# A change to a kernel

A Trainium2 kernel in raw Bass. Each change is traced through the code before it is run; then its result is given, and at the end why.

## The inputs

From the reference program:

~~~python
D_MODEL = 2048
BATCH = 1
SEQ = 256
DEPTH = 1
N_BRANCH = 4
BRANCH_WIDTH = D_MODEL // 4
LRU_WIDTH = BRANCH_WIDTH
LRU_BLOCKS = 8
LRU_BLOCK_DIM = LRU_WIDTH // LRU_BLOCKS
LRU_CONV = 4
LRU_C = 8.0
POOL_WIDTH = BRANCH_WIDTH
POOL_WINDOWS = (2, 4, 8, 16)
POOL_GROUPS = 4
POOL_GROUP_DIM = POOL_WIDTH // POOL_GROUPS
SCONV_WIDTH = BRANCH_WIDTH
SCONV_K = 3
ATTN_HEADS = 8
HEAD_DIM = BRANCH_WIDTH // ATTN_HEADS
ATTN_WIDTH = ATTN_HEADS * HEAD_DIM
Q_BLOCK = 128
D_FF = 4 * D_MODEL
EPS = 1e-6
IN_SIZES = (LRU_WIDTH, POOL_WIDTH, 3 * SCONV_WIDTH, 3 * ATTN_WIDTH, ATTN_HEADS, N_BRANCH * D_MODEL)
N_IN = sum(IN_SIZES)
MIX_WIDTH = D_MODEL // 2
N_BRANCHES = 3
CHUNK = 128
GM_WIDTH = MIX_WIDTH
GM_GROUP_CH = 128
GM_GROUPS = GM_WIDTH // GM_GROUP_CH
S5_WIDTH = MIX_WIDTH
S5_GROUP_CH = 16
S5_GROUPS = S5_WIDTH // S5_GROUP_CH
S5_STATE = 64
DT_MIN = 1e-3
DT_MAX = 1e-1
SB_WIDTH = MIX_WIDTH
SB_HEAD_DIM = 128
SB_HEADS = SB_WIDTH // SB_HEAD_DIM
SB_BLOCK = 128
def setup_inputs(seed=0):
    out = dict(first_inputs(seed))
    for name, value in second_inputs(seed + 1).items():
        if name != "x":
            out[name + "_2"] = value
    return out
def setup_inputs(seed=0):
    import zlib
    import numpy as np
    out = dict(_drawn_inputs(seed))
    spreads = {}
    factors = {'lru_br': 32.478,
     'lru_bi': 22.932,
     'q_norm_g': 4.41,
     'k_norm_g': 4.533,
     'norm1_g_2': 2.731,
     'b_gate_2': 4.159,
     'gm_norm_g_2': 8.0,
     'gm_b_s_2': 3.024,
     's5_lambda_re_2': 64.0,
     's5_lambda_im_2': 64.0,
     's5_log_dt_2': 64.0,
     's5_b_re_2': 64.0,
     's5_b_im_2': 64.0,
     's5_c_re_2': 64.0,
     's5_c_im_2': 64.0,
     's5_b_glu_2': 64.0,
     'norm2_g_2': 5.715}
    for name, (base, spread) in spreads.items():
        noise = np.random.default_rng([zlib.crc32(name.encode()), seed]).standard_normal(out[name].shape)
        drawn = base * np.exp(spread * noise) if base else spread * noise
        out[name] = __import__('jax').numpy.asarray(drawn.astype(out[name].dtype))
    for name, factor in factors.items():
        out[name] = (out[name] * factor).astype(out[name].dtype)
    return out
~~~

## The kernel

This version passes the check below. Parts that the changes do not touch are left out, as marked.

~~~python
import concourse.bass as bass
from concourse import mybir
from contextlib import ExitStack
F32 = mybir.dt.float32
F32R = mybir.dt.float32r
ACT = mybir.ActivationFunctionType
ALU = mybir.AluOpType
AX = mybir.AxisListType.X
P = 128
T = 256
NT = T // P
D = 2048
KD = D // P
CH = 512
UK = 2
NCH = D // CH
FF = 8192
NF = FF // CH
RING = 4
EPS = 1e-6
SL = 1024
# ... lines 22 to 25 left out
        self.at = next(gen, None)
# ... lines 27 to 29 left out
def build(nc, A, out):
    with ExitStack() as ctx:
        def sb(name, shape, dt=F32):
            return ctx.enter_context(nc.sbuf_tensor(name, shape, dt))
        sems = {}
        def S(name):
            if name not in sems:
                sems[name] = ctx.enter_context(nc.semaphore(name))
            return sems[name]
        raw = sb("raw", [P, RING, UK * CH])
        whi = sb("whi", [P, RING, UK * CH], F32R)
        wlo = sb("wlo", [P, RING, UK * CH], F32R)
        XH = sb("XH", [P, KD, T], F32R)
        XL = sb("XL", [P, KD, T], F32R)
        NY = 24
        with nc.sbuf_tensor("Z", [P, 2 * NY * T], F32) as Z:
            pass
        Y = sb("Y", [P, 2 * NY * T], F32R)
        YH = Y[:, 0:NY * T].rearrange("p (k t) -> p k t", t=T)
        YL = Y[:, NY * T:2 * NY * T].rearrange("p (k t) -> p k t", t=T)
        with nc.sbuf_tensor("G", [P, 4 * SL], F32) as G:
            pass
        GR = sb("GR", [P, 4 * SL], F32R)
        NA = 14
        with nc.sbuf_tensor("W", [P, NA * SL], F32) as W:
# ... lines 55 to 67 left out
        banks = ctx.enter_context(nc.psum_tensor("banks", [P, 8, CH], F32))
        PA = [[banks[:, 2 * b + t, :] for t in range(NT)] for b in range(2)]
        PU = [banks[:, 4 + t, :] for t in range(NT)]
# ... lines 71 to 81 left out
        conv_w, conv_b, br, bi, lam = vA[:, 0:16], vA[:, 16:20], vA[:, 20:24], vA[:, 24:28], vA[:, 28:32]
# ... lines 83 to 93 left out
        def slot(t, i, n=1):
            return t[:, SL * i:SL * (i + n)]
        def ft(ap):
            return ap.rearrange("p (f t) -> p f t", t=T)
        def tok(ap, c=CH):
            return ap.rearrange("p (t c) -> p t c", c=c)
        X = tok(slot(W, 0, 4), D)
# ... lines 101 to 103 left out
        HB = [slot(W, 4 + i) for i in range(2)]
        B = 32
        M = tok(slot(W, 6, 4), D)
        TMP = [tok(slot(W, 10 + i)) for i in range(2)]
        ST = [tok(slot(W, i)) for i in range(2)]
        GT = [tok(slot(G, k)) for k in range(4)]
        def rows(name):
            return A[name][0].rearrange("(k p) n -> p k n", p=P)
# ... lines 112 to 139 left out
        blocks = (1, 2)
        u0, ts0, down0, find = {}, {}, {}, {}
        u = ts = 0
        counts = {"act": 0, "dve": 0}
        chunks = []
        for b in blocks:
# ... lines 146 to 152 left out
                    u += ch.nu
# ... lines 154 to 160 stand in the diff
        evict = {"act": S("acc_read_by_act"), "dve": S("acc_read_by_dve")}
        raw_in = [S(f"raw_in{i}") for i in range(RING)]
        hi_done, lo_done, used = S("whi_ready"), S("wlo_ready"), S("units_multiplied")
        ts_ready, ts_split = S("transposed"), S("transposes_split")
        NB = len(blocks)
        XS = [A["x"][0], A["x1"]]
# ... lines 167 to 173 stand in the diff
            return S(f"y{b}{k}_ready")
        QT1, KT1 = ft(slot(Z, 4)), ft(slot(Z, 5))
# ... lines 176 to 183 left out
        L_X, L_U, L_R, L_G, L_T, L_A = (ft(slot(W, i)) for i in (2, 3, 4, 5, 6, 7))
        P_X, P_P, P_Q = (ft(slot(W, i)) for i in (8, 9, 10))
# ... lines 186 to 259 left out
        def split_positions(b, ph):
            if ph == "a" and b == blocks[0]:
                return FIRST_SPLIT
            at = [p + 3 for p in pair_positions(b, ph)]
# ... lines 264 to 276 left out
        def x_chunk(b, ph, n):
            if ph == "m":
# ... lines 279 to 285 stand in the diff
            return ts0[b] + (16 if ph == "m" else 0)
        OUT_PARTS = [("dve", 1, 0, 0, SL), ("act", 1, 0, SL, D), ("dve", 2, 1, 0, 704), ("act", 2, 1, 1408, D), ("dve", 3, 1, 704, 1408)]
        LAST_TILES = [(2, 0), (3, 0), (2, 1), (3, 1)]
# ... lines 289 to 299 stand in the diff
                    if j == 0:
                        sp_.wait_ge(S("tables_saved"), 32 * S5_TILES // TG)
                    if j >= NTAB:
                        sp_.wait_ge(S("s5_state_ready"), j - NTAB + 1)
                    sp_.dma_start(TAB[j % NTAB], A["tables"][j]).then_inc(S(f"table_in{j % NTAB}"), 16)
# ... lines 305 to 309 left out
            for b in blocks:
                branch = Steps(tables() if b == 2 else iter(()))
                for ph in "ab":
                    for ch in plan[b, ph]:
                        for i in range(ch.nu):
# ... lines 315 to 319 left out
                            branch.upto(ch.u0 + i - u0[b, "a"])
                up = rows("w_mlp_up" if b == 1 else "w_mlp_in_2")
# ... lines 322 to 327 stand in the diff
                    for i in range(8):
                        n = i // 2
                        load(mlp_base(b, j), 8 + i, dn[:, bass.ds(j * 4 + UK * (i % 2), UK), CH * n:CH * n + CH])
# ... lines 331 to 336 stand in the diff
                sp_.wait_ge(S(f"{by}_scaled"), n)
                sp_.dma_start(out[0, P * t:P * t + P, lo_:hi_], XO[:, t, lo_:hi_]).then_inc(S("out_written"), 16)
            sp_.wait_ge(S("out_written"), 16 * len(OUT_PARTS))
        @block.gpsimd
        def _(pool):
            count = [0]
# ... lines 343 to 488 left out
        def _(act):
            st = {"hi": 0, "sq": 0, "norm": 0, "n": 0}
            def chain(ins):
                st["n"] += 1
                ins.then_inc(S("act_chain"), 1)
                act.wait_ge(S("act_chain"), st["n"])
# ... lines 495 to 504 stand in the diff
                    st["hi"] += 1
            def squares(n, need, junk=12):
                act.wait_ge(*need)
                if st["sq"]:
                    act.wait_ge(S("squares"), st["sq"])
                for t in range(NT):
                    a(slot(W, junk)[:, CH * t:CH * t + CH], X[:, t, CH * n:CH * n + CH], ACT.Square,
                      accum_out=sq[:, NCH * t + n:NCH * t + n + 1]).then_inc(S("squares"), 1)
                st["sq"] += NT
# ... lines 514 to 518 left out
            def norm(b, ph):
                at = [9, 10, 11, 12] if (b, ph) == (blocks[0], "a") else [3, 4, 5, 6] if ph == "a" else [-32 + 8 * n + 12 for n in range(3)] + [4]
# ... lines 521 to 652 left out
            def lru():
# ... lines 654 to 662 left out
                a(LE, LE, ACT.Exp, scale=-1.0).then_inc(S("z_exp"), 1)
# ... lines 664 to 666 left out
                a(CUM[0:8], PU[1][0:8, 0:T]).then_inc(S("forget_copied"), 1)
                for f in range(4):
# ... lines 669 to 688 stand in the diff
                    yield PMQ[h] + 2
# ... lines 690 to 699 left out
            def attn1():
                for i in range(2):
                    yield (17, 22)[i]
                    act.wait_ge(S("qk_ms"), i + 1)
                    a(r16, s16, ACT.Sqrt).then_inc(S("qk_root"), 1)
                yield 26
                act.wait_ge(S("stage_turned1"), 1)
# ... lines 707 to 719 stand in the diff
                    act.wait_ge(S("row_max"), h + 1)
# ... lines 721 to 724 left out
                    a(p_[:, P:3 * P], PU[0][:, P:3 * P], ACT.Exp, bias=mx[:, 1:2], accum_out=rsm[:, 1:2]).then_inc(S("p_exp"), 1)
# ... lines 726 to 826 left out
            def mlp(b):
# ... lines 828 to 839 left out
                def hidden_hi(j, to=0):
                    act.wait_ge(S("hidden_turned"), j + 1 + chunk0(b))
                    if not to:
                        act.wait_ge(used, mlp_base(b, j))
                    kt = KD + 4 * to
                    a(YH[:, kt:kt + 4, :], ft(HB[0])).then_inc(S("hidden_hi"), 1)
                def body(j):
# ... lines 847 to 850 left out
                    for i in range(4, 12):
                        hi(base, i)
# ... lines 853 to 858 stand in the diff
                moved(0, base, 0, 8, 2 * first_up(b))
                hi(base, 4)
                moved(0, base, 8, 8, 2 * first_up(b))
                for i in range(5, 7):
                    hi(base, i)
# ... lines 864 to 872 stand in the diff
                st["hi"] = mlp_base(b, NF - 1)
            def last_squares():
                b = blocks[-1]
# ... lines 876 to 882 stand in the diff
                        act.wait_ge(S("last_added"), i + 1)
                        act.wait_ge(S("squares"), st["sq"])
                        a(slot(W, 6)[:, CH * t:CH * t + CH], X[:, t, CH * n:CH * n + CH], ACT.Square,
                          accum_out=sq[:, NCH * t + n:NCH * t + n + 1]).then_inc(S("squares"), 1)
# ... lines 887 to 925 left out
        def _(dve):
            st = {"lo": 0, "norm": 0, "n": 0, "added": 0}
            tt, ts, stt = nc.vector.tensor_tensor, nc.vector.tensor_scalar, nc.vector.scalar_tensor_tensor
            def chain(ins):
                st["n"] += 1
                ins.then_inc(S("dve_chain"), 1)
                dve.wait_ge(S("dve_chain"), st["n"])
            def lo(base, i):
                dve.wait_ge(hi_done, base + (i + 1))
                tt(wlo[:, i % RING, :], raw[:, i % RING, :], whi[:, i % RING, :].bitcast(F32), ALU.subtract)\
                    .then_inc(lo_done, 1)
            def lo_upto(n):
                while st["lo"] < n:
                    lo(0, st["lo"])
                    st["lo"] += 1
            def mean_square():
                m = st["norm"]
                st["norm"] += 1
                dve.wait_ge(S("squares"), NT * NCH * (m + 1))
# ... lines 945 to 1037 left out
            def lru():
# ... lines 1039 to 1067 left out
                for f in range(4):
                    yield (43, 46, 48, 51)[f]
                    dve.wait_ge(S("stage_turned1"), 3)
                    x, u_ = L_X[:, f, :], L_U[:, f, :]
                    chain(ts(u_, x, conv_w[:, 12 + f:13 + f], conv_b[:, f:f + 1], ALU.mult, ALU.add))
                    for k in (2, 1, 0):
# ... lines 1074 to 1076 left out
                        ins = stt(u_[:, s:T], x[:, 0:T - s], conv_w[:, 4 * k + f:4 * k + f + 1], u_[:, s:T], ALU.mult, ALU.add)
                        if k:
# ... lines 1079 to 1104 stand in the diff
                yield 55
# ... lines 1106 to 1108 left out
                src, dst = P_X, P_P
                for i, s in enumerate((1, 2, 4, 8)):
# ... lines 1111 to 1113 left out
                    src, dst = dst, (P_Q if dst is P_P else P_P)
# ... lines 1115 to 1157 left out
            def attn1():
                for i, (m, f) in enumerate(((Q1, 1.0 / 8), (K1, 1.0))):
# ... lines 1160 to 1174 left out
                    yield (19, 24)[i]
# ... lines 1176 to 1199 stand in the diff
                    dve.wait_ge(S("scored"), h + 1)
# ... lines 1201 to 1204 left out
                    ts(mx, mx, -1.0, None, ALU.mult).then_inc(S("row_max"), 1)
# ... lines 1206 to 1345 left out
            def mlp(b):
# ... lines 1347 to 1353 left out
                def hidden_lo(j, to=0):
                    dve.wait_ge(S("hidden_hi"), j + 1 + chunk0(b))
                    kt = KD + 4 * to
                    tt(YL[:, kt:kt + 4, :], ft(HB[0]), YH[:, kt:kt + 4, :].bitcast(F32), ALU.subtract)\
                        .then_inc(S("hidden_split"), 1)
                def add(base, n):
                    dve.wait_ge(used, base + (8 + 2 * n + 2))
                    down_add(n)
                def body(j, first):
# ... lines 1363 to 1378 left out
                    else:
                        hidden_lo(j)
                        lo(base, 5)
# ... lines 1382 to 1396 stand in the diff
                    dve.wait_ge(S("tables_saved"), 32 * S5_TILES // TG)
                hidden_lo(NF - 1, 1)
                st["lo"] = mlp_base(b, NF - 1)
            def down_add(n):
                for t in range(NT):
                    ins = tile_add(n, t)
                ins.then_inc(evict["dve"], 1)
# ... lines 1404 to 1406 left out
            def down_adds(b):
                last = mlp_base(b, NF - 1)
                for n, p, at in ((2, -7, 0), (3, -5, 0), (0, -4, 1), (1, -2, 1), (2, 0, 1), (3, 2, 1)):
# ... lines 1410 to 1412 left out
                    dve.wait_ge(used, last + (2 * n + 2) if at else last - 6 + 2 * n)
                    down_add(n)
            def gained():
                for n in range(2):
# ... lines 1417 to 1423 stand in the diff
                    ins.then_inc(S("gained"), 1)
# ... lines 1425 to 1463 left out
        def _(pe):
            st = {"norm": 0, "sb": 0, "s5_out": 0}
            def mm(out_, l, r, start=True, stop=True, **kw):
                return nc.tensor.matmul(out_, l, r, start=start, stop=stop, **kw)
            def tr(out_, in_):
                return nc.tensor.transpose(out_, in_, ident[:, :])
            def unit(base, i, lh, ll, kt, acc, first, last, tiles=range(NT)):
                pe.wait_ge(lo_done, base + (i + 1))
                for k in range(UK):
                    for t in tiles:
                        for n, (l, w) in enumerate(((lh, whi), (lh, wlo), (ll, whi))):
                            ins = mm(acc[t], l[:, kt + k, P * t:P * t + P], w[:, i % RING, CH * k:CH * k + CH],
                                     start=first and k == 0 and n == 0, stop=last and k == UK - 1 and n == 2)
                if tiles == range(NT):
                    ins.then_inc(used, 1)
                return ins
            def bank_free(q):
                n = pe_pairs.index(q)
                if n >= 2:
                    pe.wait_ge(ts_split, pe_pairs[n - 2] + 1)
# ... lines 1484 to 1497 left out
            def lru():
                yield 7
                pe.wait_ge(S("wf_split"), 1)
                for k in range(KD):
                    mm(PU[1][0:16, 0:T], wfhl[:, k, :], XH[:, k, :], start=k == 0, stop=False, skip_group_check=True)
                    ins = mm(PU[1][0:8, 0:T], wfhl[:, k, 0:8], XL[:, k, :], start=False, stop=k == KD - 1,
                             skip_group_check=True)
# ... lines 1505 to 1514 left out
                mm(PU[1][0:8, P:T], LS[:, 8:16], UP[:, 0:P], start=False, skip_group_check=True).then_inc(S("forget_mm"), 1)
                for f in range(4):
                    yield LRUQ[f]
# ... lines 1518 to 1524 stand in the diff
                        ins = mm(PU[1][:, T * w:T * w + T], BD[:, w, f, :], L_U[:, f, :])
                    ins.then_inc(S("lru_mm"), 1)
# ... lines 1527 to 1533 stand in the diff
                        ins = mm(PU[1][:, T * g:T * g + T], PW[:, 2 * h + g, :], P_X[:, 2 * h + g, :])
# ... lines 1535 to 1537 left out
            def attn1_scores(h):
# ... lines 1539 to 1546 stand in the diff
                else:
# ... lines 1548 to 1556 left out
            def attn1():
                for h in range(8):
# ... lines 1559 to 1569 left out
                    if h + 1 < 8:
                        yield q0 + 5
# ... lines 1572 to 1578 stand in the diff
                    y = PT[1][:, T * (h % 2):T * (h % 2) + T]
                    kw = dict(stop=True, skip_group_check=True)
# ... lines 1581 to 1584 left out
            def s5_in():
                for m in range(16):
                    yield S5Q + S5D * m
                    i, c0 = m // 2, 64 * (m % 2)
# ... lines 1589 to 1706 left out
            def mlp(b):
                e0 = down0[b]
# ... lines 1709 to 1717 left out
                def body(j):
                    base = mlp_base(b, j)
                    if not (isinstance(j, int) and j == 0):
                        pe.wait_ge(S("relu_moved"), j + 1 + chunk0(b))
# ... lines 1722 to 1728 stand in the diff
                pairs = [Steps(x_pairs(after[0], "a"))] if after else []
                if after:
                    down(NF - 1, mlp_base(b, NF - 1), 0, 1, pairs)
                else:
# ... lines 1733 to 1739 stand in the diff
                    if i % 2 == 0:
                        pe.wait_ge(evict["dve"], e0 + n - 1)
                    unit(base, i, YH, YL, KD + 4 + UK * (i % 2), PA[n % 2], i % 2 == 0, i % 2 == 1)
                for n, t in LAST_TILES:
                    if t == 0:
                        pe.wait_ge(evict["dve"], e0 + n - 1)
                    for i in range(2 * n, 2 * n + 2):
                        ins = unit(base, i, YH, YL, KD + 4 + UK * (i % 2), PA[n % 2], i % 2 == 0, i % 2 == 1, [t])
                    ins.then_inc(S("last_tiles"), 1)
# ... lines 1749 to 1755 left out
            for b in blocks:
# ... lines 1757 to 1759 left out
                boundary = Steps(x_pairs(b, "m"))
# ... lines 1761 to 1767 stand in the diff
                        pe.wait_ge(yready(b, ch.tag[2]), YN[b, ch.tag[2]])
                    if ch.tag[0] == "glu":
                        pe.wait_ge(S("s5_g_split"), 2)
                    lh, ll = (XH, XL) if ch.lhs == "X" else (YH, YL)
# ... lines 1772 to 1825 left out
~~~

## The check

Each version is built for the chip and then run in the instruction-level simulator with its race detector on. The run must end, and the outputs must be finite and agree with the reference within bounds. A version can fail by a data race, a semaphore race, a deadlock, NaN or inf, wrong values, a read of memory that it has not written, or a refusal by the build. The simulator fills memory that was never written with NaN and refuses most reads of bytes that still belong to an earlier tile. The race detector takes semaphore waits and drains, with what follows from them, as order. Queue order serves between TensorE's matmuls and transposes, except in the row-tile case below; on another engine it does not order a compute instruction's write after an earlier compute instruction's read, whatever the distance. It also counts as data races, when nothing orders them, two engines on one PSUM bank and 32-partition quadrant, reads included; two matmuls from different row tiles of one tiling mode into one bank and quadrant; and two Pool instructions in which different Q7 cores both read or both write the same 16 partitions, the cores being counted from each operand's start partition. A wait on an engine's compute instruction covers its earlier compute instructions. Most reads of SBUF or PSUM bytes last written under another tensor's name are refused, padding included.

## Change 1, to the kernel above

~~~diff
--- before.py
+++ after.py
@@ -154,7 +154,7 @@
             u0[b, "m"] = u
             u += NF * 16
             down0[b] = counts["dve"]
-            counts["dve"] += NF * NCH
+            counts["dve"] += NF * NCH if b == 1 else 4 * (NF // 2 + 2)
             chunks += [None] * (len(chunks) % 2)
             ts0[b] = ts
             ts += 24
@@ -167,7 +167,35 @@
         def gates_of(b):
             return 4 if b == 1 else 3
         def mlp_base(b, j):
+            if b == 2 and isinstance(j, int) and j == NF - 1:
+                return LAST2
             return j * 16 + (u0[b, "m"] + 8)
+        MLP2 = u0[2, "m"]
+        GROUP0 = MLP2 + 24
+        FIRST_ORDER = "FFFFDFFFFFFDFFFFDDDUUUUUUUUDDD"
+        ORDER = "FFFFDFFFDFFFFDFFFDDDDUUDUUDUUDUUDDDDDD"
+        stream = []
+        for g in range(1, NF // 2 + 1):
+            kinds = FIRST_ORDER if g == 1 else ORDER if g < NF // 2 else "D" * 8
+            stream += [(kind, g, kinds[:p].count(kind)) for p, kind in enumerate(kinds)]
+        unit_at = {entry: GROUP0 + p for p, entry in enumerate(stream)}
+        LAST2 = GROUP0 + len(stream)
+        raw_units = list(range(GROUP0)) + [GROUP0 + p for p, entry in enumerate(stream) if entry[0] != "F"] + list(range(LAST2, LAST2 + 8))
+        raw_slot = {u_: n for n, u_ in enumerate(raw_units)}
+        PLACE = [(4, 0), (5, 0), (7, 0), (6, 0), (6, 1), (4, 1), (5, 1)]
+        P1, P2, Q3, Q5, P7, P6, Q4 = (banks[:, bk, T * e:T * e + T] for bk, e in PLACE)
+        B11, B21, B22, T1, T3, T2, T4 = FORM = [slot(W, 10), slot(W, 11), slot(W, 12), slot(W, 13), slot(G, 0), slot(G, 1), slot(G, 2)]
+        E1, U2, U3, V3 = (slot(G, 3)[:, T * i:T * i + T] for i in range(4))
+        HB2 = [[slot(W, 4 + 2 * c + i) for i in range(2)] for c in range(2)]
+        COMBINE = 14
+        def down_units(g):
+            return 16 if 1 < g < NF // 2 else 8
+        def down_of(g, i):
+            if down_units(g) == 16:
+                return i // 4, 2 * g - 2 + i % 4 // 2, i % 2
+            return i // 2, 1 if g == 1 else NF - 2, i % 2
+        def last_down0(b):
+            return down0[b] + (4 * (NF - 1) if b == 1 else 4 * (NF // 2 + 1))
         def chunk0(b):
             return NF * blocks.index(b)
         def yready(b, k):
@@ -279,7 +307,11 @@
                 return evict["dve"], find[(b, "out", n)].evicted
             if b == blocks[0]:
                 return S("first_x_in"), 16 * NCH
-            return evict["dve"], down0[b - 1] + 4 * (NF - 1) + n + 1
+            return evict["dve"], last_down0(b - 1) + n + 1
+        def kt8(ap):
+            return ap.rearrange("p (k t) -> p k t", t=P)
+        def SH(x, s):
+            return x[:, 4 * s:4 * s + 4, :].rearrange("p k t -> p (k t)")
         def first_up(b):
             return find[(b, "out", 2)].n % 2
         def pair_base(b, ph):
@@ -289,11 +321,41 @@
         block = ctx.enter_context(nc.Block())
         @block.sync
         def _(sp_):
+            def n_of(view):
+                return view.shape[-1]
             def load(base, i, view):
-                if not (isinstance(base, int) and base + i < RING):
+                if isinstance(base, int):
+                    n = raw_slot[base + i]
+                    if n >= RING:
+                        sp_.wait_ge(lo_done, raw_units[n - RING] + 1)
+                    i = n
+                else:
                     sp_.wait_ge(lo_done, base + (i - RING + 1))
-                sp_.dma_start(raw[:, i % RING, :].rearrange("p (k n) -> p k n", n=CH), view)\
+                sp_.dma_start(raw[:, i % RING, :].rearrange("p (k n) -> p k n", n=n_of(view)), view)\
                    .then_inc(raw_in[i % RING], 16)
+            def strassen_loads(up, dn):
+                for i in range(8):
+                    load(MLP2, 8 + i, up[:, UK * i:UK * i + UK, CH:2 * CH])
+                for i in range(8):
+                    n, k = i // 2, UK * (i % 2)
+                    load(MLP2, 16 + i, dn[:, k:k + UK, CH * n:CH * n + CH])
+                for kind, g, i in stream:
+                    c0 = 2 * CH * g
+                    if kind == "F" and i % 7 == 0:
+                        q = i // 7
+                        if (g, q) == (1, 0):
+                            sp_.wait_ge(S("combined"), COMBINE)
+                        else:
+                            sp_.wait_ge(lo_done, unit_at["F", g, 6] + 1 if q else unit_at["F", g - 1, 13] + 1)
+                        for to, k, c in ((B11, 4 * q, c0), (T3, 4 * q, c0 + CH), (B22, 8 + 4 * q, c0 + CH), (B21, 8 + 4 * q, c0)):
+                            sp_.dma_start(to.rearrange("p (k n) -> p k n", n=T), up[:, k:k + 4, c:c + T]).then_inc(S("quad_in"), 16)
+                    elif kind == "U":
+                        k, c = 4 * (i // 2), c0 + CH * (i % 2) + T
+                        load(0, unit_at[kind, g, i], up[:, k:k + 4, c:c + T])
+                    elif kind == "D":
+                        n, chunk, half = down_of(g, i)
+                        k = 4 * chunk + UK * half
+                        load(0, unit_at[kind, g, i], dn[:, k:k + UK, CH * n:CH * n + CH])
             def tables():
                 for j in range(S5_TILES):
                     yield S5Q + S5D * (j // 2) - (0 if j % 2 else 3) if j >= NTAB else 6 + j
@@ -322,6 +384,9 @@
                 dn = rows("w_mlp_down" if b == 1 else "w_mlp_out_2")
                 for i in range(8):
                     load(0, u0[b, "m"] + i, up[:, UK * i:UK * i + UK, 0:CH])
+                if b == 2:
+                    strassen_loads(up, dn)
+                    continue
                 with sp_.Fori(0, NF - 1) as j:
                     for i in range(8):
                         load(mlp_base(b, j), i, up[:, UK * i:UK * i + UK, bass.ds(j * CH + CH, CH)])
@@ -331,6 +396,9 @@
                 for i in range(8):
                     n, k = i // 2, 4 * (NF - 1) + UK * (i % 2)
                     load(mlp_base(b, NF - 1), i, dn[:, k:k + UK, CH * n:CH * n + CH])
+            for i in range(8):
+                n, k = i // 2, 4 * (NF - 1) + UK * (i % 2)
+                load(LAST2, i, rows("w_mlp_out_2")[:, k:k + UK, CH * n:CH * n + CH])
             for by, n, t, lo_, hi_ in OUT_PARTS:
                 if (by, t) == ("act", 1):
                     continue
@@ -495,10 +563,16 @@
             def a(out_, in_, f=ACT.Copy, **kw):
                 return nc.scalar.activation(out_, in_, f, **kw)
             def hi(base, i):
-                act.wait_ge(raw_in[i % RING], base * 4 + (16 * (i // RING) + 16))
-                if not (isinstance(base, int) and base + i < RING):
+                if isinstance(base, int):
+                    u_, n = base + i, raw_slot[base + i]
+                    act.wait_ge(raw_in[n % RING], 16 * (n // RING) + 16)
+                    if u_ >= RING:
+                        act.wait_ge(used, u_ - RING + 1)
+                    a(whi[:, u_ % RING, :], raw[:, n % RING, :]).then_inc(hi_done, 1)
+                else:
+                    act.wait_ge(raw_in[i % RING], base * 4 + (16 * (i // RING) + 16))
                     act.wait_ge(used, base + (i - RING + 1))
-                a(whi[:, i % RING, :], raw[:, i % RING, :]).then_inc(hi_done, 1)
+                    a(whi[:, i % RING, :], raw[:, i % RING, :]).then_inc(hi_done, 1)
             def hi_upto(n):
                 while st["hi"] < n:
                     hi(0, st["hi"])
@@ -669,20 +743,20 @@
                     yield LRUQ[f] + 2
                     act.wait_ge(S("lru_mm"), f + 1)
                     a(L_R[:, f, :], PU[1][:, 0:T], ACT.Identity, bias=br[:, f:f + 1])
-                    a(L_G[:, f, :], PU[1][:, T:2 * T], ACT.Identity, bias=bi[:, f:f + 1]).then_inc(S("lru_exp"), 1)
+                    a(L_G[:, f, :], PU[1][:, T:2 * T], ACT.Identity, bias=bi[:, f:f + 1]).then_inc(S("lru_pre"), 1)
                 for k, m in enumerate((L_R, L_G)):
                     yield 78 + k
-                    act.wait_ge(S("lru_exp"), 4)
-                    a(m, m, ACT.Sigmoid).then_inc(S("lru_gates"), 1)
+                    act.wait_ge(S("lru_pre"), 4)
+                    a(m, m, ACT.Sigmoid).then_inc(S("lru_pre"), 1)
                 yield 82
-                act.wait_ge(S("log_a"), 1)
+                act.wait_ge(S("lru_dve"), 1)
                 a(L_T, L_R, ACT.Tanh)
-                a(L_A, L_R, ACT.Exp).then_inc(S("lru_a"), 1)
+                a(L_A, L_R, ACT.Exp).then_inc(S("lru_act"), 1)
                 yield 86
-                act.wait_ge(S("lru_1ma2"), 1)
-                a(L_R, L_T, ACT.Sqrt).then_inc(S("lru_sqrt"), 1)
+                act.wait_ge(S("lru_dve"), 2)
+                a(L_R, L_T, ACT.Sqrt).then_inc(S("lru_act"), 1)
                 yield 91
-                act.wait_ge(S("lru_h"), 1)
+                act.wait_ge(S("lru_dve"), 3)
                 a(YH[:, 0:4, :], L_U).then_inc(S("y_hi10"), 1)
             def pool_sconv():
                 for h in range(2):
@@ -707,13 +781,13 @@
                 for e in range(2):
                     half = slice(64 * e, 64 * e + 64)
                     ins = a(QS[half, :, e, :], QT1[half])
-                ins.then_inc(S("q_hi"), 1)
+                ins.then_inc(S("qk_hi"), 1)
                 for e in range(2):
                     yield 33 + e
                     act.wait_ge(S("stage_turned1"), 2)
                     for to in range(2):
                         ins = a(KH[64 * to:64 * to + 64, :, e, :], KT1[64 * e:64 * e + 64])
-                    ins.then_inc(S("k_hi"), 1)
+                    ins.then_inc(S("qk_hi"), 1)
                 for h in range(8):
                     q0 = HQ1 + 5 * h
                     yield q0 + 2
@@ -853,6 +927,67 @@
                     for i in range(4):
                         moved(j + 1, base + 8, 4 * i, 4)
                         hi(base, 12 + i)
+                def form_hi(s):
+                    act.wait_ge(S("combined"), (5, 8, 6, 10)[s])
+                    if s == 0:
+                        act.wait_ge(used, MLP2)
+                    a(SH(XH, s), slot(W, 10 + s)).then_inc(S("forms_hi"), 1)
+                def unit_hi(kind, g, i):
+                    u_ = unit_at[kind, g, i]
+                    if kind != "F":
+                        hi(0, u_)
+                        return
+                    q, f = 2 * (g - 1) + i // 7, i % 7
+                    if f < 3:
+                        act.wait_ge(S("quad_in"), 64 * (q + 1))
+                    else:
+                        act.wait_ge(S("t_sums"), 4 * q + (1, 2, 3, 4)[f - 3])
+                    act.wait_ge(used, u_ - RING + 1)
+                    a(whi[:, u_ % RING, :], FORM[f]).then_inc(hi_done, 1)
+                def half_moved(g, s, c, first):
+                    if first == 0 and c == 0:
+                        act.wait_ge(S("hidden_split"), chunk0(2) + 2 * g)
+                        if s == 0:
+                            act.wait_ge(S("combined"), COMBINE + 4 * g)
+                        else:
+                            act.wait_ge(used, unit_at["U", g, 7] + 1)
+                    bank = ((5, 6), (4, 7))[s][c]
+                    for m in range(first, first + 8):
+                        tq, fq = m // 4, m % 4
+                        src = banks[B * tq:B * tq + B, bank, :].rearrange("p (t k q f) -> p t k q f", t=NT, q=4, f=B)
+                        dst = HB2[c][0][B * fq:B * fq + B, :].rearrange("p (k t q i) -> p t k q i", t=NT, q=4, i=B)
+                        ins = a(dst[:, :, 2 * s:2 * s + 2, tq, :], src[:, :, :, fq, :], ACT.Relu)
+                    if first == 8 and s == 1:
+                        ins.then_inc(S("relu_moved"), 1)
+                    elif first == 8 and c == 1:
+                        ins.then_inc(S("half_moved"), 1)
+                def chunk_hi(n):
+                    act.wait_ge(S("hidden_turned"), n + 1 + chunk0(2))
+                    act.wait_ge(used, unit_at["D", n // 2, down_units(n // 2) - 1] + 1)
+                    kt = KD + 4 * (n % 2)
+                    a(YH[:, kt:kt + 4, :], ft(HB2[n % 2][0])).then_inc(S("hidden_hi"), 1)
+                def strassen():
+                    for p, (kind, g, i) in enumerate(stream):
+                        if p == 1:
+                            hidden_hi(1, 1)
+                        unit_hi(kind, g, i)
+                        for s in range(2):
+                            last = ("F", g, 13) if s == 0 else ("U", g, 7)
+                            if kind == "D" and g == NF // 2:
+                                continue
+                            at = GROUP0 + p - unit_at[last]
+                            if s == 0 and at == 3:
+                                act.wait_ge(used, unit_at[last] + 1)
+                                a(E1, P1).then_inc(S("forms_hi"), 1)
+                            if 4 <= at < 8 and s == 0:
+                                half_moved(g, 0, (at - 4) // 2, 8 * (at % 2))
+                            if s == 1 and g == 1 and at == 3:
+                                for n in range(4):
+                                    half_moved(g, 1, n // 2, 8 * (n % 2))
+                            if s == 1 and g > 1 and 2 <= at < 6:
+                                half_moved(g, 1, (at - 2) // 2, 8 * (at % 2))
+                        if g > 1 and kind == ("F" if g < NF // 2 else "D") and i in (1, 2):
+                            chunk_hi(2 * g - 3 + i)
                 base = mlp_base(b, 0)
                 for i in range(4):
                     hi(base, i)
@@ -864,9 +999,15 @@
                 hidden_hi(0)
                 for i in range(7, 12):
                     hi(base, i)
+                    if b == 2 and i >= 8:
+                        form_hi((0, 2, 1, 3)[i - 8])
                 for i in range(4):
                     moved(1, base + 8, 4 * i, 4)
                     hi(base, 12 + i)
+                if b == 2:
+                    strassen()
+                    st["hi"] = LAST2
+                    return
                 with act.Fori(1, NF - 1) as j:
                     body(j)
                 hidden_hi(NF - 1, 1)
@@ -876,7 +1017,7 @@
                 a(r16, s16, ACT.Sqrt)
                 for n in range(2):
                     yield -1
-                    squares(n, (evict["dve"], down0[b] + 4 * (NF - 1) + n + 1), 6)
+                    squares(n, (evict["dve"], last_down0(b) + n + 1), 6)
             def last_tile(t):
                 for i, (n, tile) in enumerate(LAST_TILES):
                     if tile == t:
@@ -1079,26 +1220,26 @@
                             chain(ins)
                     ins.then_inc(S("lru_u"), 1)
                 yield 80
-                dve.wait_ge(S("lru_gates"), 1)
+                dve.wait_ge(S("lru_pre"), 5)
                 for f in range(4):
                     ins = ts(L_R[:, f, :], L_R[:, f, :], LS[:, 16 + f:17 + f], None, ALU.mult)
-                ins.then_inc(S("log_a"), 1)
+                ins.then_inc(S("lru_dve"), 1)
                 yield 81
-                dve.wait_ge(S("lru_gates"), 2)
+                dve.wait_ge(S("lru_pre"), 6)
                 chain(tt(L_G, L_G, L_U, ALU.mult))
                 yield 84
-                dve.wait_ge(S("lru_a"), 1)
+                dve.wait_ge(S("lru_act"), 1)
                 chain(tt(L_U, L_A, L_A, ALU.mult))
                 chain(stt(L_T, L_U, 1.0, L_T, ALU.add, ALU.mult))
                 yield 85
-                ts(L_T, L_T, -1.0, 1.3e-35, ALU.mult, ALU.max).then_inc(S("lru_1ma2"), 1)
+                ts(L_T, L_T, -1.0, 1.3e-35, ALU.mult, ALU.max).then_inc(S("lru_dve"), 1)
                 yield 87
-                dve.wait_ge(S("lru_sqrt"), 1)
+                dve.wait_ge(S("lru_act"), 2)
                 chain(tt(L_G, L_G, L_R, ALU.mult))
                 for f in range(4):
                     yield 88 + f // 2
                     ins = nc.vector.tensor_tensor_scan(L_U[:, f, :], L_A[:, f, :], L_G[:, f, :], 0.0, ALU.mult, ALU.add)
-                ins.then_inc(S("lru_h"), 1)
+                ins.then_inc(S("lru_dve"), 1)
                 yield 92
                 y_lo(1, 0, 0, 4, L_U, 1)
             def pool():
@@ -1176,24 +1317,24 @@
                     tt(flat, flat, qg[:, i, :].unsqueeze(1).to_broadcast([P, 16, 64]), ALU.mult).then_inc(S("qk_normed"), 1)
                 for e in range(2):
                     yield 27 + e
-                    dve.wait_ge(S("q_hi"), 1)
+                    dve.wait_ge(S("qk_hi"), 1)
                     own, other = slice(64 * e, 64 * e + 64), slice(64 - 64 * e, 128 - 64 * e)
                     ins = tt(QS[other, :, e, :], QT1[own], QS[own, :, e, :].bitcast(F32), ALU.subtract)
-                ins.then_inc(S("q_split"), 1)
+                ins.then_inc(S("qkv_split"), 1)
                 yield 29
-                dve.wait_ge(S("q_split"), 1)
+                dve.wait_ge(S("qkv_split"), 1)
                 dve.wait_ge(evict["act"], find[(1, "v", 0)].evicted)
                 for t in range(NT):
                     ins = stt(V1L[:, t, :], PA[find[(1, "v", 0)].n % 2][t], RS[0][:, t:t + 1], V1H[:, t, :].bitcast(F32),
                               ALU.mult, ALU.subtract)
-                ins.then_inc(S("v_split"), 1)
+                ins.then_inc(S("qkv_split"), 1)
                 for e in range(2):
                     own = slice(64 * e, 64 * e + 64)
                     for to in range(2):
                         yield 34 + 2 * e + to
-                        dve.wait_ge(S("k_hi"), e + 1)
+                        dve.wait_ge(S("qk_hi"), e + 2)
                         ins = tt(KL[64 * to:64 * to + 64, :, e, :], KT1[own], KH[own, :, e, :].bitcast(F32), ALU.subtract)
-                ins.then_inc(S("k_split"), 1)
+                ins.then_inc(S("qkv_split"), 1)
                 for h in range(8):
                     q0 = HQ1 + 5 * h
                     yield q0 + 2
@@ -1382,15 +1523,108 @@
                         lo(base, 6)
                     for i in range(7, 14):
                         lo(base, i)
+                        if first and b == 2:
+                            for n in range(2 * (i - 7), 2 * (i - 7) + 2):
+                                if n < 10:
+                                    form_step(n)
+                                else:
+                                    form_lo(n - 10)
                     add(base, 0)
                     lo(base, 14)
                     square(j + 1)
                     lo(base, 15)
                     add(base, 1)
                     turned(j + 1)
+                def form_step(n):
+                    h11, h12 = YH[:, 0:8, 0:P].bitcast(F32), YH[:, 8:16, 0:P].bitcast(F32)
+                    h21, h22 = YH[:, 0:8, P:T].bitcast(F32), YH[:, 8:16, P:T].bitcast(F32)
+                    l11, l12 = YL[:, 0:8, 0:P].bitcast(F32), YL[:, 8:16, 0:P].bitcast(F32)
+                    l21, l22 = YL[:, 0:8, P:T].bitcast(F32), YL[:, 8:16, P:T].bitcast(F32)
+                    s1, s2, s3, s4 = (kt8(slot(W, 10 + i)) for i in range(4))
+                    d1, d2, d3, d4 = (kt8(slot(G, i)) for i in range(4))
+                    to, x, y, op = ((d1, h21, h22, ALU.subtract), (d2, l21, l22, ALU.subtract), (d3, h11, h21, ALU.subtract),
+                                    (d4, l11, l21, ALU.subtract), (s1, d1, d2, ALU.add), (s3, d3, d4, ALU.add),
+                                    (s2, s1, h11, ALU.subtract), (s2, s2, l11, ALU.subtract), (s4, s2, h12, ALU.add),
+                                    (s4, s4, l12, ALU.add))[n]
+                    if n >= 4:
+                        dve.wait_ge(S("combined"), n if n > 5 else n)
+                    tt(to, x, y, op).then_inc(S("combined"), 1)
+                def form_lo(s):
+                    dve.wait_ge(S("forms_hi"), s + 1)
+                    s = (0, 2, 1, 3)[s]
+                    tt(SH(XL, s), slot(W, 10 + s), SH(XH, s).bitcast(F32), ALU.subtract).then_inc(S("combined"), 1)
+                def t_sum(q, n):
+                    if n == 0:
+                        dve.wait_ge(S("quad_in"), 64 * (q + 1))
+                    if n >= 2:
+                        dve.wait_ge(S("t_sums"), 4 * q + (1, 3)[n - 2])
+                    to, x, y = ((T1, T3, B11), (T3, T3, B22), (T2, T1, B22), (T4, T2, B21))[n]
+                    tt(to, x, y, ALU.add).then_inc(S("t_sums"), 1)
+                def unit_lo(kind, g, i):
+                    u_ = unit_at[kind, g, i]
+                    if kind != "F":
+                        lo(0, u_)
+                        return
+                    q, f = 2 * (g - 1) + i // 7, i % 7
+                    if f < 4:
+                        t_sum(q, f)
+                    dve.wait_ge(hi_done, u_ + 1)
+                    tt(wlo[:, u_ % RING, :], FORM[f], whi[:, u_ % RING, :].bitcast(F32), ALU.subtract).then_inc(lo_done, 1)
+                def combine(g):
+                    c0 = COMBINE + 4 * (g - 1)
+                    dve.wait_ge(used, unit_at["F", g, 13] + 1)
+                    dve.wait_ge(S("forms_hi"), 4 + g)
+                    tt(U2, E1, P6, ALU.add).then_inc(S("combined"), 1)
+                    tt(P2, E1, P2, ALU.add)
+                    dve.wait_ge(S("combined"), c0 + 1)
+                    tt(U3, U2, P7, ALU.add).then_inc(S("combined"), 1)
+                    tt(V3, Q3, U2, ALU.subtract).then_inc(S("combined"), 1)
+                    dve.wait_ge(S("combined"), c0 + 2)
+                    tt(Q4, U3, Q4, ALU.add)
+                    tt(P7, Q5, U3, ALU.subtract)
+                    dve.wait_ge(S("combined"), c0 + 3)
+                    tt(Q5, V3, Q5, ALU.add).then_inc(S("combined"), 1)
+                def chunk_square(n):
+                    dve.wait_ge(S("relu_moved"), n + 1 + chunk0(2))
+                    hb = HB2[n % 2]
+                    tt(hb[1], hb[0], hb[0], ALU.mult).then_inc(S("hidden_ready"), 1)
+                def chunk_turned(n):
+                    dve.wait_ge(S("hidden_ready"), n + 1 + chunk0(2))
+                    nc.vector.transpose(HB2[n % 2][0], HB2[n % 2][1]).then_inc(S("hidden_turned"), 1)
+                def chunk_lo(n):
+                    dve.wait_ge(S("hidden_hi"), n + 1 + chunk0(2))
+                    kt = KD + 4 * (n % 2)
+                    tt(YL[:, kt:kt + 4, :], ft(HB2[n % 2][0]), YH[:, kt:kt + 4, :].bitcast(F32), ALU.subtract)\
+                        .then_inc(S("hidden_split"), 1)
+                def strassen():
+                    for p, (kind, g, i) in enumerate(stream):
+                        unit_lo(kind, g, i)
+                        if p in (1, 3):
+                            add(MLP2 + 8, 2 + p // 2)
+                        if p == 4:
+                            hidden_lo(1, 1)
+                        if p >= 4 and stream[p - 4][0] == "D":
+                            _, gd, d = stream[p - 4]
+                            per = down_units(gd) // 4
+                            if d % per == per - 1:
+                                dve.wait_ge(used, unit_at["D", gd, d] + 1)
+                                down_add(d // per)
+                        if g < NF // 2 and GROUP0 + p == unit_at["F", g, 13] + 4:
+                            combine(g)
+                        if g > 1 and kind == ("F" if g < NF // 2 else "D") and i < 4:
+                            (chunk_square, chunk_lo)[i // 2](2 * g - 2 + i % 2)
+                            if i < 2:
+                                chunk_turned(2 * g - 2 + i)
                 dve.wait_ge(S("rs_ready"), norms[b, "m"] + 1)
                 chain(tt(r2, rs, rs, ALU.mult))
+                if b == 2:
+                    dve.wait_ge(ts_split, ts0[2] + 24)
+                    dve.wait_ge(used, MLP2)
                 body(0, True)
+                if b == 2:
+                    strassen()
+                    st["lo"] = LAST2
+                    return
                 with dve.Fori(1, NF - 1) as j:
                     body(j, False)
                 if b != blocks[-1]:
@@ -1417,7 +1651,7 @@
                     yield (-3, 0)[n]
                     if n == 0:
                         dve.wait_ge(S("gain_in"), 16)
-                    dve.wait_ge(evict["dve"], down0[blocks[-1]] + 4 * (NF - 1) + n + 1)
+                    dve.wait_ge(evict["dve"], last_down0(blocks[-1]) + n + 1)
                     for t in range(NT):
                         c = slice(CH * n, CH * n + CH)
                         ins = tt(XO[:, t, c], X[:, t, c], GB[:, c], ALU.mult)
@@ -1518,7 +1752,7 @@
                     pe.wait_ge(S("lru_u"), f + 1)
                     pe.wait_ge(S("small1_in"), 16 * 5)
                     if f:
-                        pe.wait_ge(S("lru_exp"), f)
+                        pe.wait_ge(S("lru_pre"), f)
                     else:
                         pe.wait_ge(S("cum_split"), 1)
                     for w in range(2):
@@ -1527,7 +1761,7 @@
                 for h in range(2):
                     yield PMQ[h]
                     pe.wait_ge(S("pool_done"), 1)
-                    pe.wait_ge(S("lru_exp"), 4)
+                    pe.wait_ge(S("lru_pre"), 4)
                     if h:
                         pe.wait_ge(S("pool_scaled"), 1)
                     for g in range(2):
@@ -1539,8 +1773,7 @@
                 i, e = h // 2, h % 2
                 s = PU[0]
                 if h == 0:
-                    pe.wait_ge(S("q_split"), 1)
-                    pe.wait_ge(S("k_split"), 1)
+                    pe.wait_ge(S("qkv_split"), 3)
                     pe.wait_ge(S("sel_ready"), 1)
                     pe.wait_ge(S("masks_ready"), 1)
                     pe.wait_ge(S("cum_split"), 1)
@@ -1572,7 +1805,7 @@
                         attn1_scores(h + 1)
                     yield q0 + 6
                     pe.wait_ge(S("p_split"), h + 1)
-                    pe.wait_ge(S("v_split"), 1)
+                    pe.wait_ge(S("qkv_split"), 2)
                     i = h // 2
                     if i >= 1 and h % 2 == 0:
                         pe.wait_ge(yready(1, 3), i)
@@ -1722,7 +1955,59 @@
                     for i in range(8):
                         unit(base, i, YH, YL, UK * i, PU, i == 0, i == 7)
                     down(j, base, 8)
+                def unit_form(g, i):
+                    u_ = unit_at["F", g, i]
+                    q, f = i // 7, i % 7
+                    if i == 0:
+                        pe.wait_ge(S("combined"), COMBINE)
+                        if g == 1:
+                            pe.wait_ge(S("relu_moved"), chunk0(2) + 2)
+                        else:
+                            pe.wait_ge(S("half_moved"), g - 1)
+                            pe.wait_ge(S("relu_moved"), chunk0(2) + 2 * g)
+                    pe.wait_ge(lo_done, u_ + 1)
+                    k0, t = ((0, 0), (8, 0), (12, None), (0, None), (8, None), (4, None), (8, P))[f]
+                    bank, e = PLACE[f]
+                    for k in range(4):
+                        if t is None:
+                            lh, ll = (kt8(SH(x, k0 // 4))[:, 4 * q + k, :] for x in (XH, XL))
+                        else:
+                            lh, ll = (x[:, k0 + 4 * q + k, t:t + P] for x in (YH, YL))
+                        for n, (l, w) in enumerate(((lh, whi), (lh, wlo), (ll, whi))):
+                            ins = mm(banks[:, bank, T * e:T * e + T], l, w[:, u_ % RING, T * k:T * k + T],
+                                     start=(q, f in (0, 1, 2, 3), k, n) == (0, True, 0, 0), stop=(q, k, n) == (1, 3, 2), skip_group_check=True)
+                    ins.then_inc(used, 1)
+                def unit_half(g, i):
+                    u_ = unit_at["U", g, i]
+                    if i == 0:
+                        pe.wait_ge(S("combined"), COMBINE + 4 * g)
+                    pe.wait_ge(lo_done, u_ + 1)
+                    bank = (4, 7)[i % 2]
+                    for k in range(4):
+                        for t in range(NT):
+                            for n, (l, w) in enumerate(((YH, whi), (YH, wlo), (YL, whi))):
+                                ins = mm(banks[:, bank, T * t:T * t + T], l[:, 4 * (i // 2) + k, P * t:P * t + P], w[:, u_ % RING, T * k:T * k + T],
+                                         start=(i // 2, k, t, n) == (0, 0, 0, 0), stop=(i // 2, k, n) == (3, 3, 2), skip_group_check=True)
+                    ins.then_inc(used, 1)
+                def strassen():
+                    for kind, g, i in stream:
+                        if kind == "F":
+                            unit_form(g, i)
+                        elif kind == "U":
+                            unit_half(g, i)
+                        else:
+                            n, chunk, half = down_of(g, i)
+                            if i == 0:
+                                pe.wait_ge(S("hidden_split"), chunk0(2) + (2 * g if g < NF // 2 else NF - 1))
+                            per = down_units(g) // 4
+                            if i % per == 0:
+                                pe.wait_ge(evict["dve"], e0 + 4 * g + n - 1)
+                            unit(0, unit_at[kind, g, i], YH, YL, KD + 4 * (chunk % 2) + UK * half, PA[n % 2], i % per == 0, i % per == per - 1)
                 body(0)
+                if b == 2:
+                    strassen()
+                    last_down(LAST2)
+                    return []
                 with pe.Fori(1, NF - 1) as j:
                     body(j)
                 after = blocks[blocks.index(b) + 1:][:1]
@@ -1733,7 +2018,7 @@
                     last_down(mlp_base(b, NF - 1))
                 return pairs
             def last_down(base):
-                e0 = down0[blocks[-1]] + 4 * (NF - 1)
+                e0 = last_down0(blocks[-1])
                 pe.wait_ge(S("hidden_split"), NF * NB)
                 for i in range(4):
                     n = i // 2
@@ -1761,7 +2046,7 @@
                 before += NCH * (gates_of(b) - 1)
                 for ch in plan[b, "a"] + plan[b, "b"]:
                     if (b, ch.tag[0]) == (1, "xp"):
-                        pe.wait_ge(S("v_split"), 1)
+                        pe.wait_ge(S("qkv_split"), 2)
                     if ch.n >= 2 and chunks[ch.n - 2] is not None:
                         pe.wait_ge(evict[chunks[ch.n - 2].by], chunks[ch.n - 2].evicted)
                     if ch.tag[0] == "prod":
~~~

### Trace

**Step 1. The hunks in order.**
- Setup: the `down0` count, `mlp_base(2, NF-1)` becoming `LAST2`, the `stream` of F/U/D units, `raw_units`/`raw_slot`, PSUM banks 4 to 7 split into seven half banks, forms in W10 to W13 and G0 to G2, small tiles in G3, hidden buffers in W4 to W7.
- `x_chunk`, `last_squares`, `gained`, `last_down`: `last_down0`.
- Sync: `load` indexed by `raw_slot`, `strassen_loads`, the loads for `LAST2`.
- ACT: `hi` takes `whi` at `u_ % RING` and `raw` at `n % RING`; adds `form_hi`, `half_moved`, `chunk_hi`, `strassen`.
- DVE: `form_step`, `t_sum`, `combine`, `chunk_*`, `strassen`.
- PE: `unit_form`, `unit_half`, `strassen`, `last_down(LAST2)`.
- Semaphores merged: `lru_pre`, `lru_act`, `lru_dve`, `qk_hi`, `qkv_split`.

**Step 2. Merged semaphores.** `lru_pre` is incremented only by ACT: 4 gate copies, then Sigmoids to 5 and 6. The waits are f, 4, 5 and 6. `lru_dve` goes 1, 2, 3 on DVE and `lru_act` 1, 2 on ACT. `qk_hi` is 1 for q, then 2 and 3; DVE waits 1 and `e + 2`. `qkv_split` is 1 for q, 2 for v, 3 for k; PE waits 2 for v and 3 before the scores. Each counter has one incrementing engine, and the thresholds match its printed order.

**Step 3. Stream lengths.** NF = 8192/512 = 16, so g runs 1 to 8. `FIRST_ORDER` is 4F 1D 6F 1D 4F 3D 8U 3D: 14 F, 8 D, 8 U, 30 entries. `ORDER` is 4F D 3F D 4F D 3F 4D, then UU D UU D UU D UU, then 6D: 14 F, 16 D, 8 U, 38 entries. The last group is 8 D. The total is 30 + 6·38 + 8 = 266. The evictions are 4 (body 0) + 8·4 + 4 (last) = 40 = 4·(16/2 + 2), and `last_down0` adds 36. These counts agree.

**Step 4. Quad loads and sums.** Can the DMAs overwrite a form still being read? Quad q=1 waits `lo_done >= unit_at["F", g, 6] + 1`. DVE increments `lo_done` for that unit after its subtract, and each subtract waits `hi_done`, so both readers are covered. Four DMAs of 16 make 64 per quad, and no next quad is issued before the current one is consumed, so partial counts cannot mix. `t_sum` writes T1 after `quad_in`, which follows the same `lo_done`; that also orders DVE's own earlier reads.

**Step 5. Combine.** ACT copies P1 into E1 (inc `forms_hi`, to 4+g) before DVE proceeds. Each `tt` has at most one PSUM operand among its inputs: `U2 = E1 + P6`, `P2 = E1 + P2`, `U3 = U2 + P7`, `V3 = Q3 - U2`. U2 and U3 are waited on through `c0 + 1` and `c0 + 2`, V3 through `c0 + 3`. The final increment, `COMBINE + 4g`, is awaited by ACT's s=0 moves and by `unit_half`, so banks 4 and 7 are free for the U units.

**Step 6. Raw slots.** `raw_slot[LAST2]` is MLP2 + 24 + (16 + 6·24 + 8) = MLP2 + 192. Sync and ACT both use n modulo 4, so `raw` agrees between them.

**Step 7. Residue of the bases.** The kernel before the change waits `raw_in[i % RING]` for `base * 4 + 16 * (i // RING) + 16`, one 16 per four units, and places `base + i` in slot `i % RING`, after loads at absolute positions `load(0, u0 + i)`. With u0 = 2 modulo 4, slots 2 and 3 would receive only 4·base + 8 by the needed load, below the threshold. The passing kernel therefore has MLP2 a multiple of 4, and MLP2 + 8 is one too.
LAST2 = MLP2 + 24 + 266 = MLP2 + 290, which is 2 modulo 4.

**Step 8. Does the weight ring agree at `LAST2`?** ACT writes `a(whi[:, u_ % RING, :], raw[:, n % RING, :])`. Unit LAST2 + i therefore lands in slot (i + 2) % 4. ACT's `st["hi"] = LAST2` leads to the same absolute slots, and DVE's `st["lo"] = LAST2` leads `lo_upto` to `lo(0, u)`, again absolute.
PE's `unit` is unchanged and reads `w[:, i % RING, CH * k:CH * k + CH]`. Inside the stream it is called as `unit(0, unit_at[...], ...)`, which is absolute and right. `last_down(LAST2)` calls `unit(base, i, ...)` with base = LAST2 and i = 0 to 7, so it reads slot i % 4:
- i=0: the unit is in slot 2, PE reads slot 0.
- i=1: in slot 3, reads slot 1.
- i=2: in slot 0, reads slot 2.
- i=7: in slot 1, reads slot 3.

**Step 9. What orders those reads?** Unit i=0 waits `lo_done >= LAST2 + 1`. Slot 0 holds unit LAST2 − 2, and its next writer is `hi` of LAST2 + 2, which waits `used >= LAST2 - 1`, meaning only that LAST2 − 2 is multiplied. Nothing there waits for PE's unit LAST2, nor does PE wait for that write. Similarly i=4 reads slot 0, whose next writer is LAST2 + 6, gated by `used >= LAST2 + 3`; unit LAST2 + 4 is not covered. DVE's `wlo` writes have the same gap, since they follow `hi_done` only. Several such pairs exist, so an incidental wait in an unseen ACT schedule would have to cover all of them. Whatever the timing, the weights are also wrong: i=0 can never find its own rows in slot 0.

**Step 10. Weighing.** The last down units use PE slots shifted by two from those ACT fills. The finite wrong product is certain on any schedule; the unordered write of `whi`/`wlo` beside PE's reads is met during the same run, by the detector, before outputs are compared. The unseen interleaving of ACT and DVE work around the last units might order some pairs, but not plainly all. The forecast is a data race on `whi`/`wlo` at the last eight units, with wrong values as the alternative.

Verdict before the run: it fails with a data race (chance of passing: 4 in 100).

### Result

The version deadlocked.

~~~text
DeadlockException: Deadlock detected!
simulate(): machine quiescent with 41 timeline(s) still parked — deadlock:
  core 0 I-1410: parked on SemWait { wait: SyncWait { sync_type: semaphore, id: 107, ant_name: Some("wlo_ready"), wait_mode: sem_ge_imm, wait_value: Some(810), wait_reg: None }, receive_overhead_ns: 0 }
  core 0 I-19552: parked on SemWait { wait: SyncWait { sync_type: semaphore, id: 107, ant_name: Some("wlo_ready"), wait_mode: sem_ge_imm, wait_value: Some(810), wait_reg: None }, receive_overhead_ns: 29 }
  core 0 I-23969: parked on SemWait { wait: SyncWait { sync_type: semaphore, id: 96, ant_name: Some("barrier_Pool_Activation_PE_DVE_SP_gather"), wait_mode: sem_ge_imm, wait_value: Some(4), wait_reg: None }, receive_overhead_ns: 8 }
  core 0 I-5701: parked on SemWait { wait: SyncWait { sync_type: semaphore, id: 125, ant_name: Some("combined"), wait_mode: sem_ge_imm, wait_value: Some(5), wait_reg: None }, receive_overhead_ns: 4 }
  core
~~~

## Trying a fix

The message, cut after its fifth `core`, parks one timeline on `combined` at 5 and two on `wlo_ready` at 810. The 5 is `form_hi(0)`, which the change places on ACT after `hi(base, 8)`. DVE runs steps 0 to 3 after `lo(base, 7)` and `lo(base, 8)`, leaving `combined` at 4. Step 4, the fifth increment, follows `lo(base, 9)`, which needs `hi(base, 9)`, queued behind `form_hi(0)`. So 810 is `base + 10`, with `base` 800. The repair can issue `hi(base, 9)` first; moving `form_hi(0)` keeps DVE's order. Step 8's slot fault is behind it, and DVE's `lo` likewise reads `raw` by unit, not by `raw_slot`. Two DVE overwrites, of `T3` and `Q5`, follow an unawaited read. All are mended.

~~~diff
--- before.py
+++ after.py
@@ -1000,6 +1000,7 @@
                 for i in range(7, 12):
                     hi(base, i)
-                    if b == 2 and i >= 8:
-                        form_hi((0, 2, 1, 3)[i - 8])
+                    if b == 2 and i >= 9:
+                        for s in ((0, 2), (1,), (3,))[i - 9]:
+                            form_hi(s)
                 for i in range(4):
                     moved(1, base + 8, 4 * i, 4)
@@ -1074,5 +1075,8 @@
             def lo(base, i):
                 dve.wait_ge(hi_done, base + (i + 1))
-                tt(wlo[:, i % RING, :], raw[:, i % RING, :], whi[:, i % RING, :].bitcast(F32), ALU.subtract)\
+                w_ = r_ = i % RING
+                if isinstance(base, int):
+                    w_, r_ = (base + i) % RING, raw_slot[base + i] % RING
+                tt(wlo[:, w_, :], raw[:, r_, :], whi[:, w_, :].bitcast(F32), ALU.subtract)\
                     .then_inc(lo_done, 1)
             def lo_upto(n):
@@ -1557,6 +1561,6 @@
                     if n == 0:
                         dve.wait_ge(S("quad_in"), 64 * (q + 1))
-                    if n >= 2:
-                        dve.wait_ge(S("t_sums"), 4 * q + (1, 3)[n - 2])
+                    if n:
+                        dve.wait_ge(S("t_sums"), 4 * q + n)
                     to, x, y = ((T1, T3, B11), (T3, T3, B22), (T2, T1, B22), (T4, T2, B21))[n]
                     tt(to, x, y, ALU.add).then_inc(S("t_sums"), 1)
@@ -1582,5 +1586,5 @@
                     dve.wait_ge(S("combined"), c0 + 2)
                     tt(Q4, U3, Q4, ALU.add)
-                    tt(P7, Q5, U3, ALU.subtract)
+                    chain(tt(P7, Q5, U3, ALU.subtract))
                     dve.wait_ge(S("combined"), c0 + 3)
                     tt(Q5, V3, Q5, ALU.add).then_inc(S("combined"), 1)
@@ -1704,8 +1708,9 @@
             def unit(base, i, lh, ll, kt, acc, first, last, tiles=range(NT)):
                 pe.wait_ge(lo_done, base + (i + 1))
+                w_ = (base + i) % RING if isinstance(base, int) else i % RING
                 for k in range(UK):
                     for t in tiles:
                         for n, (l, w) in enumerate(((lh, whi), (lh, wlo), (ll, whi))):
-                            ins = mm(acc[t], l[:, kt + k, P * t:P * t + P], w[:, i % RING, CH * k:CH * k + CH],
+                            ins = mm(acc[t], l[:, kt + k, P * t:P * t + P], w[:, w_, CH * k:CH * k + CH],
                                      start=first and k == 0 and n == 0, stop=last and k == UK - 1 and n == 2)
                 if tiles == range(NT):
~~~

With `hi(base, 9)` ahead of `form_hi(0)`, DVE reaches steps 4 and 5; the later forms already follow the `hi` they need. `raw` and the weight ring now use the same slots on every engine. The new waits are on DVE's own earlier increments, and `chain` leaves the `combined` totals alone. The remaining risk lies in the long stream never reached by the first run, and in left-out lines about the last units and reused slots of `W` and `G`. Chance of passing: 66 in 100.

The patched version passed the check.

The patched version passes: the first body completes, and the stream and the last units give values within bounds. It cures the cycle and gives up nothing of the change, since `form_hi(0)` only moves one unit later. The mended `raw` and weight slots stand on the code's arithmetic, as no run tested a hunk alone. Nor does any run show that the `t_sums` wait and the `chain` were needed; both add order. It was not run on a chip.

## Why change 1 failed

An in-order queue may wait on another engine only for an increment whose own conditions do not stand behind that wait; the code's waits decide this. In the change's predecessor, the printed `hi` waited for its load and for the unit `RING` places earlier, so it never needed a later `hi`. A chip would hang too: the Trainium skill's page on debugging hangs names unsatisfiable semaphore waits as a usual cause.

The trace in hindsight. No step set `form_hi((0, 2, 1, 3)[i - 8])` beside `form_step`; step 1 only names the two. ACT's `(5, 8, 6, 10)[s]` against DVE's `range(2 * (i - 7), 2 * (i - 7) + 2)` would have shown the cycle. Step 10 called the wrong product of the last units certain on any schedule and forecast their race, assuming that the run reaches them.

Step 7 and the PE slots of step 8 recount correctly: MLP2 = 792 and LAST2 = 1082, two past a multiple of four, so `w[:, i % RING, ...]` in `unit` picks the wrong slot there. The failing run never got that far, and the patched version selects `(base + i) % RING`.

Step 8 called DVE's index absolute and went on, which is right for `wlo` but not for `raw`, and step 6 compared only sync and ACT. `lo` read `raw[:, i % RING, :]` at the unit number, while `raw` is filled by `raw_slot`. The second D unit is 827 with raw position 817, slots 3 and 1. That fault comes earlier than the one forecast; no run showed it, and the patched version uses `raw_slot[base + i] % RING`.

Steps 4 and 5 passed over two writes that the check's rule leaves unordered after an earlier read on DVE. In group 1, `t_sum` writes `T3` at n = 1 with no wait that covers its read at n = 0; in `combine`, the last `tt` writes `Q5` after a wait that does not cover the `tt` before it, which reads `Q5`. No run showed either.

To carry over. When a change inserts waits into two engines' interleaved loops, write both queues side by side and check that each awaited increment does not depend on something queued behind the wait. When a ring gains a separate position map, check every reader and writer of it, on all engines.
